# A change to a kernel

A Trainium2 kernel in raw Bass. Each change is traced through the code before it is run; then its result is given, and at the end why.

## The inputs

From the reference program:

~~~python
D_MODEL = 1024
BATCH = 1
SEQ = 256
DEPTH = 2
N_HEADS = 16
HEAD_DIM = D_MODEL // N_HEADS
Q_BLOCK = 128
POOL_WINDOWS = (2, 4, 8, 16)
N_POOL_GROUPS = len(POOL_WINDOWS)
POOL_CH = D_MODEL // N_POOL_GROUPS
N_EXPERTS = 32
N_EXPERT_GROUPS = 4
EXPERTS_PER_GROUP = N_EXPERTS // N_EXPERT_GROUPS
TOPK_GROUPS = 1
TOP_K = 2
D_FF_EXPERT = D_MODEL // 2
EXPERT_BLOCK = 256
N_MIXERS = 2
N_ATTN = (DEPTH + 1) // 2
N_POOL = DEPTH // 2
RMS_EPS = 1e-6
N_EVEN = (DEPTH + 1) // 2
N_ODD = DEPTH // 2
M_WIDTH = D_MODEL // 2
M_HEADS = 4
M_HEAD_DIM = M_WIDTH // M_HEADS
M_CONV = 4
QKV_BLOCK = 4
M_CHUNK = 64
S_WIDTH = D_MODEL // 2
S_GROUP = 16
S_GROUPS = S_WIDTH // S_GROUP
S_STATE = 64
DT_MIN = 1e-3
DT_MAX = 1e-1
IN_EVEN = 2 * M_WIDTH + S_WIDTH
MIX_EVEN = M_WIDTH + S_WIDTH
H_EXPAND = 128
H_HEADS = D_MODEL // H_EXPAND
H_WIDTH = H_HEADS * H_EXPAND
H_CHUNK = 64
IN_ODD = 4 * H_WIDTH
D_FF = -(-8 * D_MODEL // (3 * 256)) * 256
EPS = 1e-6
_drawn_inputs = setup_inputs
def setup_inputs(seed=0):
    out = dict(first_inputs(seed))
    for name, value in second_inputs(seed + 1).items():
        if name != "x":
            out[name + "_2"] = value
    return out
def setup_inputs(seed=0):
    import zlib
    import numpy as np
    out = dict(_drawn_inputs(seed))
    spreads = {}
    factors = {'ab_conv_b_2': 4.808,
     'ab_a_re_2': 200.0,
     'ab_b_glu_2': 27.221,
     'c_lb_raw_2': 7.749,
     'ab_a_im_2': 31.6,
     'ab_log_dt_2': 34.472,
     'ab_b_re_2': 43.696,
     'ab_b_im_2': 43.944,
     'ab_c_re_2': 43.12,
     'ab_c_im_2': 44.504}
    for name, (base, spread) in spreads.items():
        noise = np.random.default_rng([zlib.crc32(name.encode()), seed]).standard_normal(out[name].shape)
        drawn = base * np.exp(spread * noise) if base else spread * noise
        out[name] = __import__('jax').numpy.asarray(drawn.astype(out[name].dtype))
    for name, factor in factors.items():
        out[name] = (out[name] * factor).astype(out[name].dtype)
    return out
~~~

## The kernel

This version passes the check below. Parts that the changes do not touch are left out, as marked.

~~~python
from contextlib import ExitStack
import numpy as np
import concourse.bass as bass
from concourse import mybir
ALU = mybir.AluOpType
ACT = mybir.ActivationFunctionType
F32 = mybir.dt.float32
I32 = mybir.dt.int32
U32 = mybir.dt.uint32
AX = mybir.AxisListType
P = 128
D = 1024
# ... lines 13 to 20 left out
QUAD = P // SLOTS
FIRST_QUADS = N_EXPERTS // QUAD
MORE = 2 * S // SLOTS
QUADS = FIRST_QUADS + MORE // QUAD
# ... lines 25 to 34 left out
RING = 6
# ... lines 36 to 68 left out
class Chain:
    def __init__(self, eng, sem):
        self.eng, self.sem, self.n = eng, sem, 0
    def __call__(self, ins):
        self.n += 1
        ins.then_inc(self.sem, 1)
        self.eng.wait_ge(self.sem, self.n)
        return ins
class WeightRing:
    def __init__(self, buffer, landed, used):
# ... lines 79 to 81 left out
        self.total = [0] * RING
        self.next = 0
    def add(self, key, source, k, n, loads=1):
        slot = len(self.units) % RING
        self.total[slot] += 16 * loads
        self.units.append((key, source, k, n))
        self.landed_at.append(self.total[slot])
    def view(self, n, k, m):
        return self.buffer[:, n % RING, 0:k * m].rearrange("p (k m) -> p k m", k=k)
    def take(self, pe, key):
# ... lines 92 to 95 left out
        pe.wait_ge(self.landed[n % RING], self.landed_at[n])
# ... lines 97 to 99 left out
def build_program(nc, A, out, stages, probe):
    with ExitStack() as ctx:
# ... lines 102 to 106 left out
        ring_buffer = sb("ring_buffer", [P, RING, UNIT])
# ... lines 108 to 142 left out
        weights_landed = [sem(f"weights_landed{i}") for i in range(RING)]
        weights_used = sem("weights_used")
        stage_done = sem("stage_done")
        dve_step = sem("dve_step")
        ring = WeightRing(ring_buffer, weights_landed, weights_used)
# ... lines 148 to 155 left out
        def run_stages(name, eng):
            for n, f in enumerate(programs[name]):
                if n:
                    eng.wait_ge(stage_done, 4 * n)
                if f is not None:
                    f(eng)
                eng.drain().then_inc(stage_done, 1)
        def release(pe):
            pe.drain().then_inc(weights_used, 1)
        def stream_units(first, last):
            def f(sp):
                for n in range(first, last):
                    _, source, k, m = ring.units[n]
                    if n >= RING:
                        sp.wait_ge(weights_used, n - RING + 1)
                    sp.dma_start(ring.view(n, k, m), source).then_inc(weights_landed[n % RING], 16)
# ... lines 172 to 201 left out
        def conditioning(layer):
            n0 = len(ring.units)
            for c in range(12):
                ring.add(("ada", layer, c), columns(A["ada_w"][layer], 512 * c, 512), KD, 512)
            stream.append(stream_units(n0, len(ring.units)))
# ... lines 207 to 220 left out
            def pe_(pe):
# ... lines 222 to 224 left out
                for c in range(12):
# ... lines 226 to 231 left out
                    ins.then_inc(weights_used, 1)
# ... lines 233 to 306 left out
        def attention():
            w_in, w_o = A["attn_w_in"][0], A["attn_w_o"][0]
            n0 = len(ring.units)
# ... lines 310 to 314 left out
            stream.append(stream_units(n0, len(ring.units)))
# ... lines 316 to 359 left out
            def take_projection(eng, n, copy):
                eng.wait_ge(p_ready, n + 1)
# ... lines 362 to 519 left out
        quad_signals = [sem("quad_" + n) for n in (
            "picked", "weighted", "w_turned", "w_copied", "g_ready", "u_ready", "silu_done", "prod_done", "xa_ready",
            "xb_ready", "xa_taken", "xb_taken", "p_turned", "p_copied", "ya_ready", "yb_ready", "ya_taken", "yb_taken",
            "combined", "step")]
        def experts(layer):
# ... lines 525 to 552 left out
            quad_live = take(QUADS, dt=I32)
# ... lines 554 to 580 left out
            def route_dve(dve):
# ... lines 582 to 609 left out
                for t in range(TT):
                    for i in range(2):
                        ins = dve.tensor_scalar(hot[:, t, i, :], iota_e, chosen_f[:, t, i:i + 1], None, ALU.is_equal)
                v(ins)
                dve.tensor_tensor(member, hot[:, :, 0, :], hot[:, :, 1, :], ALU.add).then_inc(member_ready, 1)
                for t in range(TT):
                    for i in range(2):
                        v(dve.tensor_tensor_reduce(junk, hot[:, t, i, :], scores[:, t, :], 1.0, 0.0, ALU.mult, ALU.add,
                                                   raw_gate[:, t, i:i + 1]))
                v(dve.tensor_tensor(gate_sum, raw_gate[:, :, 0], raw_gate[:, :, 1], ALU.add))
                v(dve.reciprocal(gate_inv, gate_sum))
                v(dve.tensor_tensor(gate, raw_gate, gate_inv.unsqueeze(2).to_broadcast([P, TT, 2]), ALU.mult))
                dve.wait_ge(ranked, r0)
                count = ps[:, 1, 64:96]
                v(dve.tensor_scalar(n_more, count, float(SLOTS), None, ALU.is_gt))
                for j in range(2, S // SLOTS):
                    v(dve.scalar_tensor_tensor(out=n_more, in0=count, scalar=float(SLOTS * j), in1=n_more,
                                               op0=ALU.is_gt, op1=ALU.add))
                v(dve.tensor_tensor_scan(more_end, ones[:, 0:N_EXPERTS], n_more, 0.0, ALU.mult, ALU.add))
                v(dve.tensor_tensor(more_slot, more_end, n_more, ALU.subtract))
                v(dve.tensor_scalar(first_slot, iota_e, float(SLOTS), None, ALU.mult))
                v(dve.scalar_tensor_tensor(out=more_slot, in0=more_slot, scalar=float(SLOTS), in1=first_slot,
                                           op0=ALU.mult, op1=ALU.subtract))
                v(dve.tensor_scalar(more_slot, more_slot, float(SLOTS * (N_EXPERTS - 1)), None, ALU.add))
                rank = ps[:, 1, 0:TT * N_EXPERTS].rearrange("p (t e) -> p t e", t=TT)
                wide = [P, TT, N_EXPERTS]
                v(dve.tensor_scalar(beyond, rank, float(SLOTS), None, ALU.is_ge))
                v(dve.tensor_tensor(beyond, beyond, more_slot.unsqueeze(1).to_broadcast(wide), ALU.mult))
                v(dve.tensor_tensor(slot_of, rank, first_slot.unsqueeze(1).to_broadcast(wide), ALU.add))
                v(dve.tensor_tensor(slot_of, slot_of, beyond, ALU.add))
                for t in range(TT):
                    for i in range(2):
                        v(dve.tensor_tensor_reduce(junk, hot[:, t, i, :], slot_of[:, t, :], 1.0, 0.0, ALU.mult, ALU.add,
                                                   dest[:, t, i:i + 1]))
                shape = [P, MORE, N_EXPERTS]
                v(dve.tensor_tensor(ended, const("iota16").unsqueeze(2).to_broadcast(shape),
                                    more_end.unsqueeze(1).to_broadcast(shape), ALU.is_ge))
                v(dve.tensor_reduce(block_expert, ended, AX.X, ALU.add))
                v(dve.memset(quad_live, 1))
                dve.tensor_scalar(table[:, 0, :], block_expert, float(N_EXPERTS - 1), None, ALU.min)
                dve.tensor_scalar(quad_live[:, FIRST_QUADS:QUADS],
                                  block_expert.rearrange("p (q j) -> p q j", j=QUAD)[:, :, 0], float(N_EXPERTS), None, ALU.is_lt)
                v(dve.tensor_scalar(table[:, 1, :], block_expert, float(N_EXPERTS), None, ALU.is_lt))
                dve.memset(y, 0.0).then_inc(table_ready, 1)
            stage(route_pe, route_act, route_dve)
            n0, UNITS = len(ring.units), 2 * RING
            assert n0 >= RING
            base = list(ring.total)
            for i in range(QUADS):
                for u in range(UNITS):
                    ring.add(("moe", layer, i, u), None, 8, 512, loads=2)
            def load_experts(sp):
                def half(u, j, expert):
                    phase = u // 2
                    w = A[("exp_w1", "exp_w3", "exp_w2")[phase // 2]][layer]
                    k, n = (4, 512) if phase < 4 else (2, D)
                    rows = slice((phase % 2) * k * P, (phase % 2 + 1) * k * P)
                    source = w[bass.ds(expert, 1), rows, :].rearrange("a (k p) n -> p (a k) n", p=P)
                    return ring_buffer[:, (n0 + u) % RING, j * 2048:(j + 1) * 2048].rearrange("p (k n) -> p k n", k=k), source
                def load(u, j, i, expert, **cond):
                    if j == 0:
                        sp.wait_ge(weights_used, n0 + u - RING + 1 + UNITS * i)
                    to, source = half(u, j, expert)
                    sp.dma_start(to, source, **cond).then_inc(weights_landed[(n0 + u) % RING], 16)
                with sp.Fori(0, FIRST_QUADS) as i:
                    for u in range(UNITS):
                        for j in range(2):
                            load(u, j, i, QUAD * i + 2 * (u % 2) + j)
                sp.wait_ge(table_ready, r0)
                with sp.Fori(0, QUADS - FIRST_QUADS) as i:
                    at = [bass.ds(QUAD * i + j, 1) for j in range(QUAD)]
                    expert = [sp.value_load(table[0:1, 0, a], min_val=0, max_val=N_EXPERTS - 1) for a in at]
                    live = [sp.value_load(table[0:1, 1, a], min_val=0, max_val=1) for a in at]
                    for u in range(UNITS):
                        for j in range(2):
                            b = 2 * (u % 2) + j
                            load(u, j, i + FIRST_QUADS, expert[b], cond=(live[b] > 0))
            stream.append(load_experts)
            (picked, weighted, w_turned, w_copied, g_ready, u_ready, silu_done, prod_done, xa_ready, xb_ready, xa_taken,
             xb_taken, p_turned, p_copied, ya_ready, yb_ready, ya_taken, yb_taken, combined, quad_step) = quad_signals
# ... lines 690 to 695 stand in the diff
                        ins = pe.matmul(ps[:, BXA + k // 4, (k % 4) * P:(k % 4 + 1) * P], xn[:, t, k * P:(k + 1) * P],
                                        pick[:, t, :], start=(t == 0), stop=(t == TT - 1))
                        if n is not None and k == 0 and t == 0:
                            ins.then_inc(weights_used, 1)
                    if k == 3:
                        ins.then_inc(xa_ready, 1)
                ins.then_inc(xb_ready, 1)
            def quads_pe(pe):
                for b in range(4):
                    ins = pe.matmul(ps[:, b, :], ident, y[:, 0:512], start=True, stop=False, skip_group_check=True)
                ins.then_inc(combined, 1)
                pe.wait_ge(picked, j0 + 1)
                gather(pe, None)
                def unit(i, u):
                    slot = (n0 + u) % RING
                    pe.wait_ge(weights_landed[slot], base[slot] + 32 * (u // RING + 1) + 64 * i)
                    return [ring_buffer[:, slot, j * 2048:(j + 1) * 2048] for j in range(2)]
                def up(i, u0, bank, ready):
                    for phase in range(2):
                        halves = [w.rearrange("p (k n) -> p k n", k=4) for h in range(2) for w in unit(i, u0 + 2 * phase + h)]
                        for k in range(4):
                            for j in range(QUAD):
                                c = slice(SLOTS * j, SLOTS * j + SLOTS)
                                ins = pe.matmul(ps[c, bank, :], xgT[:, 4 * phase + k, c], halves[j][:, k, :],
                                                start=(phase == 0 and k == 0), stop=(phase == 1 and k == 3))
                                if k == 3 and (j == 1 or j == 3 and phase == 0):
                                    ins.then_inc(weights_used, 1)
                                if u0 == 4 and phase == k == j == 0:
                                    ins.then_inc(weights_used, 1)
                    ins.then_inc(ready, 1)
                def quad(i):
                    pe.wait_ge(weighted, j0 + i + 1)
                    pe.wait_ge(xa_taken, j0 + i + 1)
                    for t in range(TT):
                        ins = pe.transpose(ps[:, BXA, t * P:(t + 1) * P], pick_w[:, t, :], ident)
                    ins.then_inc(w_turned, 1)
                    pe.wait_ge(xb_taken, j0 + i + 1)
                    pe.wait_ge(yb_taken, j0 + i + 1)
                    up(i, 0, BG, g_ready)
                    pe.wait_ge(ya_taken, j0 + i + 1)
                    up(i, 4, BU, u_ready)
                    pe.wait_ge(w_copied, i0 + i + 1)
                    pe.wait_ge(picked, j0 + i + 2)
                    gather(pe, i)
                    pe.wait_ge(prod_done, i0 + i + 1)
                    for f in range(4):
                        ins = pe.transpose(ps[:, BG, f * P:(f + 1) * P], prod[:, f * P:(f + 1) * P], ident)
                    ins.then_inc(p_turned, 1)
                    pe.wait_ge(p_copied, i0 + i + 1)
                    for phase in range(2):
                        halves = [w.rearrange("p (k n) -> p k n", k=2) for h in range(2) for w in unit(i, 8 + 2 * phase + h)]
                        for half, (bank, ready) in enumerate(((BU, ya_ready), (BG, yb_ready))):
                            for k in range(2):
                                for j in range(QUAD):
                                    c = slice(SLOTS * j, SLOTS * j + SLOTS)
                                    ins = pe.matmul(ps[c, bank, :], prodT[:, 2 * phase + k, c],
                                                    halves[j][:, k, half * 512:(half + 1) * 512],
                                                    start=(phase == 0 and k == 0), stop=(phase == 1 and k == 1))
                                    if half == k == 1 and (j == 1 or j == 3 and phase == 0):
                                        ins.then_inc(weights_used, 1)
                            if phase:
                                ins.then_inc(ready, 1)
                    for half, taken in enumerate((ya_taken, yb_taken)):
                        pe.wait_ge(taken, j0 + i + 2)
                        for t in range(TT):
                            ins = pe.matmul(ps[:, 2 * half + t, :], pick_wT[:, t, :], y[:, half * 512:(half + 1) * 512],
                                            start=False, stop=False, skip_group_check=True)
                            if half == 0 and t == 0:
# ... lines 764 to 771 stand in the diff
                    return eng.activation(o, src, ACT.Identity, scale=G[:, k:k + 1], bias=H[:, k:k + 1])
                return eng.tensor_scalar(o, src, G[:, k:k + 1], H[:, k:k + 1], ALU.mult, ALU.add)
            def quads_act(act):
                act.wait_ge(xb_ready, j0 + 1)
                for k in range(4, 8):
                    ins = taken_x(act, 0, k, True)
# ... lines 778 to 784 stand in the diff
                    for k in range(4, 8):
                        ins = taken_x(act, i, k, True)
                    ins.then_inc(xb_taken, 1)
# ... lines 788 to 793 stand in the diff
                step0 = (4 + 5 * QUADS) * layer
                def step(ins, count):
                    ins.then_inc(quad_step, 1)
                    dve.wait_ge(quad_step, step0 + count)
                def build(count):
                    for n, a in enumerate((part, part2)):
                        step(dve.tensor_tensor(a, slot, dest[:, :, n:n + 1].to_broadcast(shape), ALU.is_equal), count + n + 1)
                    dve.tensor_tensor(pick, part, part2, ALU.add).then_inc(picked, 1)
                    for n, a in enumerate((part, part2)):
                        step(dve.tensor_tensor(a, a, gate[:, :, n:n + 1].to_broadcast(shape), ALU.mult), count + n + 3)
                    dve.tensor_tensor(pick_w, part, part2, ALU.add).then_inc(weighted, 1)
                build(0)
                dve.wait_ge(xa_ready, j0 + 1)
                for k in range(4):
                    ins = taken_x(dve, 0, k, False)
# ... lines 809 to 815 stand in the diff
                    count = 4 + 5 * i
                    step(dve.tensor_scalar(dest, dest, float(-P), None, ALU.add), count + 1)
                    dve.wait_ge(xb_ready, j0 + i + 1)
                    build(count + 1)
                    dve.wait_ge(silu_done, i0 + i + 1)
                    dve.wait_ge(u_ready, i0 + i + 1)
                    dve.tensor_tensor(prod, silu_g, ps[:, BU, :], ALU.mult).then_inc(prod_done, 1)
                    dve.wait_ge(xa_ready, j0 + i + 2)
                    for k in range(4):
                        ins = taken_x(dve, i, k, False)
                    ins.then_inc(xa_taken, 1)
                    dve.wait_ge(p_turned, i0 + i + 1)
# ... lines 828 to 833 stand in the diff
                g = gates[:, 1, :]
                for t in range(TT):
                    for half in range(2):
                        cols_ = slice(512 * half, 512 * half + 512)
                        v(dve.tensor_tensor(xn[:, t, cols_], ps[:, 2 * half + t, :], g[:, cols_], ALU.mult))
                        dve.tensor_tensor(x[:, t, cols_], x[:, t, cols_], xn[:, t, cols_], ALU.add)
            stage(None, None, add_dve)
        def pooling():
            ring.add(("pool_w",), A["pool_w"][0].rearrange("g (k p) e -> p (g k) e", p=P), KD, 256)
            stream.append(stream_units(len(ring.units) - 1, len(ring.units)))
            take = carve()
            PAD = 16
            sums = [take(2, PAD + S) for _ in range(2)]
            pooledT = take(KD, S)
            row_scale = take(D)
            scale_loaded, pooled, y_ready = sem("pool_scale_loaded"), sem("pool_pooled"), sem("pool_y_ready")
            def act_(act):
                act.dma_start(row_scale, A["pool_scale"][0].partition_broadcast(P)).then_inc(scale_loaded, 16)
            def pe_(pe):
                w = ring.take(pe, ("pool_w",))
                for g in range(4):
                    pe.wait_ge(pooled, g + 1)
                    for t in range(TT):
                        for k in range(2):
                            ins = pe.matmul(ps[:, 4 * (g % 2) + 2 * t + g // 2, 0:256], pooledT[:, 2 * g + k, t * P:(t + 1) * P],
                                            w[:, 2 * g + k, :], start=(k == 0), stop=(k == 1))
                    ins.then_inc(y_ready, 1)
                release(pe)
            def dve_(dve):
                v = chain["dve"]
                for s in sums:
                    dve.memset(s[:, :, 0:PAD], 0.0)
                for g, window in enumerate(WINDOWS):
                    h = hT[:, 2 * g:2 * g + 2, :]
                    v(dve.tensor_copy(sums[0][:, :, PAD:], h))
                    step, at = 1, 0
                    while step < window:
                        v(dve.tensor_tensor(sums[1 - at][:, :, PAD:], sums[at][:, :, PAD:],
                                            sums[at][:, :, PAD - step:PAD + S - step], ALU.add))
                        step, at = 2 * step, 1 - at
                    inverse = const("inverse_count")[:, g * S:(g + 1) * S]
                    v(dve.tensor_tensor(sums[at][:, :, PAD:], sums[at][:, :, PAD:],
                                        inverse.unsqueeze(1).to_broadcast([P, 2, S]), ALU.mult))
                    dve.tensor_tensor(pooledT[:, 2 * g:2 * g + 2, :], sums[at][:, :, PAD:], h, ALU.subtract).then_inc(pooled, 1)
                    dve.wait_ge(pooled, g + 1)
                dve.wait_ge(scale_loaded, 16)
                v(dve.tensor_tensor(row_scale, row_scale, gates[:, 0, :], ALU.mult))
                dve.wait_ge(y_ready, 4)
                for g in range(4):
                    for t in range(TT):
                        cols_ = slice(256 * g, 256 * g + 256)
                        v(dve.tensor_tensor(xn[:, t, cols_], ps[:, 4 * (g % 2) + 2 * t + g // 2, 0:256],
                                            row_scale[:, cols_], ALU.mult))
                        dve.tensor_tensor(x[:, t, cols_], x[:, t, cols_], xn[:, t, cols_], ALU.add)
            stage(pe_, act_, dve_)
        def final_norm():
            norm(None, turn=False)
            row_gain = carve()(D)
            loaded_g = sem("final_gain_loaded")
            def act_(act):
                act.dma_start(row_gain, A["norm_final_g"].partition_broadcast(P)).then_inc(loaded_g, 16)
            def dve_(dve):
                dve.wait_ge(loaded_g, 16)
                for t in range(TT):
                    dve.tensor_tensor(x[:, t, :], xn[:, t, :], row_gain, ALU.mult)
            stage(None, act_, dve_)
        residual_signals = [sem(f"residual_{n}") for n in ("gain_loaded", "summed", "meaned", "rooted")]
        def normed_residual(ready, ready0, gain_row):
            gain_loaded, summed, meaned, rooted = residual_signals
            u = uses["normed residual"]
            uses["normed residual"] += 1
            ssq, ms, rt, rstd = small[:, 8:12], small[:, 12:14], small[:, 14:16], small[:, 16:18]
            row_gain = hT[:, 0:4, :].rearrange("p k s -> p (k s)")
            def act_(act):
                act.wait_ge(ready, ready0 + 4)
                act.dma_start(row_gain, gain_row.partition_broadcast(P)).then_inc(gain_loaded, 16)
                for half in range(2):
                    for t in range(TT):
                        act.activation(xn[:, t, 512 * half:512 * half + 512], ps[:, 2 * half + t, :], ACT.Square,
                                       accum_out=ssq[:, 2 * half + t:2 * half + t + 1]).then_inc(summed, 1)
# ... lines 914 to 943 left out
        ffn_signals = [sem(f"ffn_{n}") for n in ("up_ready", "silu_done", "act_ready", "ready")]
        def feed_forward(layer):
# ... lines 946 to 950 left out
            n0 = len(ring.units)
# ... lines 952 to 956 left out
            stream.append(stream_units(n0, len(ring.units)))
# ... lines 958 to 960 left out
            up_ready, silu_done, act_ready, ready = ffn_signals
            f0 = FT * layer
            def pe_(pe):
                f = 0
                for c, n in chunks:
# ... lines 966 to 976 left out
                    pe.drain().then_inc(weights_used, 2)
# ... lines 978 to 989 left out
            def act_(act):
                for f in range(FT):
# ... lines 992 to 994 left out
                    act.activation(silu[:, f % 2, :], ps[:, f % 8, 0:S], ACT.Silu).then_inc(silu_done, 1)
                act_after(act)
            def dve_(dve):
                for f in range(FT):
                    dve.wait_ge(silu_done, f0 + f + 1)
# ... lines 1000 to 1007 left out
        def mixer_ab():
            norm(col("norm_g_2", 0, 8))
            n0 = len(ring.units)
# ... lines 1011 to 1015 left out
            stream.append(stream_units(n0, len(ring.units)))
# ... lines 1017 to 1480 left out
        def mixer_c():
            norm(col("norm_g_2", 32, 8))
            n0 = len(ring.units)
# ... lines 1484 to 1487 left out
            stream.append(stream_units(n0, len(ring.units)))
# ... lines 1489 to 1600 left out
            k_ready, k_taken, s_ready, s_taken, u_ready, states, o_ready, o_summed, o_taken = (
                sem("c_" + n) for n in ("k_ready", "k_taken", "s_ready", "s_taken", "u_ready", "states", "o_ready", "o_summed",
                                        "o_taken"))
            def heads_pe(pe):
# ... lines 1605 to 1615 left out
                def second(h):
# ... lines 1617 to 1624 left out
                    ins.then_inc(u_ready, 1)
# ... lines 1626 to 1643 left out
            def heads_act(act):
                for h in range(8):
                    act.wait_ge(k_ready, h + 1)
                    if h >= 2:
                        act.wait_ge(u_ready, h - 1)
# ... lines 1649 to 1660 left out
            def heads_dve(dve):
# ... lines 1662 to 1666 left out
                for h in range(8):
# ... lines 1668 to 1673 left out
                    dve.wait_ge(u_ready, h + 1)
# ... lines 1675 to 1777 left out
        if override is not None and name in override:
# ... lines 1779 to 1791 left out
~~~

## The check

Each version is built for the chip and then run in the instruction-level simulator with its race detector on. The run must end, and the outputs must be finite and agree with the reference within bounds. A version can fail by a data race, a semaphore race, a deadlock, NaN or inf, wrong values, a read of memory that it has not written, or a refusal by the build. The simulator fills memory that was never written with NaN and refuses most reads of bytes that still belong to an earlier tile.

## Change 1, to the kernel above

~~~diff
--- before.py
+++ after.py
@@ -690,6 +690,18 @@
             i0 = QUADS * layer
             j0 = (QUADS + 1) * layer
             BXA, BXB, BG, BU = 4, 5, 6, 7
+            def each_quad(eng, quad, signals, frees_units=False, steps=0):
+                with eng.Fori(0, QUADS) as i:
+                    live = eng.value_load(quad_live[0:1, bass.ds(i, 1)], min_val=0, max_val=1)
+                    with eng.If(live > 0):
+                        quad(i)
+                    with eng.Else():
+                        if frees_units:
+                            eng.drain().then_inc(weights_used, UNITS)
+                        for s in signals:
+                            eng.sem_inc(s, 1)
+                        if steps:
+                            eng.sem_inc(quad_step, steps)
             def gather(pe, n):
                 for k in range(KD):
                     for t in range(TT):
@@ -764,8 +776,8 @@
                                 ins.then_inc(weights_used, 1)
                     ins.then_inc(combined, 1)
                 ring.next += UNITS * QUADS
-                with pe.Fori(0, QUADS) as i:
-                    quad(i)
+                each_quad(pe, quad, (w_turned, g_ready, u_ready, xa_ready, xb_ready, p_turned, ya_ready, yb_ready, combined),
+                          frees_units=True)
             def taken_x(eng, i, k, on_act):
                 o, src = xgT[:, k, :], ps[:, BXA + k // 4, (k % 4) * P:(k % 4 + 1) * P]
                 if on_act:
@@ -778,7 +790,7 @@
                     if k == 4:
                         ins.then_inc(ya_taken, 1)
                 ins.then_inc(xb_taken, 1)
-                with act.Fori(0, QUADS) as i:
+                def quad(i):
                     act.wait_ge(g_ready, i0 + i + 1)
                     act.activation(silu_g, ps[:, BG, :], ACT.Silu).then_inc(silu_done, 1)
                     act.wait_ge(xb_ready, j0 + i + 2)
@@ -788,6 +800,7 @@
                     act.wait_ge(combined, j0 + i + 1)
                     act.wait_ge(ya_ready, i0 + i + 1)
                     act.copy(y[:, 0:512], ps[:, BU, :]).then_inc(ya_taken, 1)
+                each_quad(act, quad, (silu_done, xb_taken, ya_taken))
             def quads_dve(dve):
                 shape = [P, TT, P]
                 slot = const("iota").unsqueeze(1).to_broadcast(shape)
@@ -809,7 +822,7 @@
                     if k == 0:
                         ins.then_inc(yb_taken, 1)
                 ins.then_inc(xa_taken, 1)
-                with dve.Fori(0, QUADS) as i:
+                def quad(i):
                     dve.wait_ge(combined, j0 + i + 1)
                     dve.wait_ge(w_turned, i0 + i + 1)
                     dve.tensor_copy(pick_wT, ps[:, BXA, 0:2 * P].rearrange("p (t c) -> p t c", t=TT)).then_inc(w_copied, 1)
@@ -828,6 +841,7 @@
                     dve.tensor_copy(prodT, ps[:, BG, :].rearrange("p (f c) -> p f c", f=4)).then_inc(p_copied, 1)
                     dve.wait_ge(yb_ready, i0 + i + 1)
                     dve.tensor_copy(y[:, 512:1024], ps[:, BG, :]).then_inc(yb_taken, 1)
+                each_quad(dve, quad, (w_copied, prod_done, xa_taken, p_copied, yb_taken, picked, weighted), steps=5)
             stage(quads_pe, quads_act, quads_dve)
             def add_dve(dve):
                 v = chain["dve"]
~~~

### Trace

1. The diff, hunk by hunk.
 - Hunk 1 adds `each_quad`: a `Fori(0, QUADS)`, a `value_load` of `quad_live[0:1, i]`, an `If` that runs `quad(i)`, and an `Else` that adds 1 to each listed semaphore, optionally `UNITS` to `weights_used` behind a drain, and `steps` to `quad_step`.
 - Hunk 2: PE uses it with nine signals and `frees_units=True`.
 - Hunks 3 and 4: the ACT loop body becomes `quad`, with signals `silu_done, xb_taken, ya_taken`.
 - Hunks 5 and 6: the same for DVE, with seven signals and `steps=5`.
 - No buffer, bank or shape changes.

2. Constants. `QUAD * i + 2 * (u % 2) + j` addresses four blocks, so QUAD = 4 and SLOTS = 32. FIRST_QUADS = 32/4 = 8, MORE = 512/32 = 16, QUADS = 12, and UNITS = 2 * 6 = 12.

3. Who writes `quad_live` before the new reads? `v(dve.memset(quad_live, 1))` is waited on, then `dve.tensor_scalar(quad_live[:, FIRST_QUADS:QUADS], ...)` fills 8..11. That write carries no increment. The reads are in the next stage, which waits for `stage_done >= 4 * n`, and the DVE contribution is `eng.drain().then_inc(stage_done, 1)`. By the Trainium skill on PSUM, a drain waits for the engine to go fully idle. All three readers are ordered. The values are 0 or 1 in an I32 tile, within `max_val=1`, and the index runs 0..11 in 12 columns.

4. Is a dead quad really empty? `block_expert` counts the `more_end` values not above the block index, so it never falls as the index grows. If block 4q has value 32, blocks 4q+1..4q+3 do too. Quads 0..7 are always live, and after the first dead quad all are dead. Quad 11 is live only with at least 13 overflow blocks. The 512 picks over 32 experts average 16 each against 32 slots, so dead quads are to be expected. All three engines read the same flags and take the same branch.

5. Does the `Else` of PE add the right amount to `weights_used`? `up(i, 0)`: phase 0 gives j = 1 and 3, phase 1 gives j = 1, so 3. `up(i, 4)`: 3 plus 1 at phase = k = j = 0, so 4. `gather(pe, i)`: 1. Down projection: 2 + 1 = 3. Combine, half 0, t 0: 1. The sum is 12 = UNITS.

6. The other PE counts: `w_turned`, `g_ready`, `u_ready`, `xa_ready`, `xb_ready`, `p_turned`, `ya_ready`, `yb_ready` and `combined` each rise by 1 in a live quad, and all nine are listed. Combine increments `combined` once after both halves. The prelude adds the extra one that `j0 = (QUADS + 1) * layer` expects.

7. ACT in a live quad: silu adds 1 to `silu_done`, the takes add 1 to `xb_taken`, and the y copy adds 1 to `ya_taken`. DVE: `w_copied`, `picked`, `weighted`, `prod_done`, `xa_taken`, `p_copied` and `yb_taken` rise by 1 each. `quad_step` rises by 1 for `dest` plus 4 inside `build`, 5 in all. Both lists match, so totals leave no missing increment and no deadlock from counts.

8. Ring side. SP still loops over all quads. Its dead loads use `cond=(live[b] > 0)`; the `unit` waits of the former loop demanded their landing counts even when dead, so the conditional form is relied on to increment. PE now runs ahead by 12 units. Can a later real load overwrite a slot still being read? The drain in `Else` precedes the increment, so live matmuls are finished. Can a later `take` pass early? Its threshold `landed_at` is the sum of every increment up to that unit, and the next real load of that slot needs that unit released first. The wait needs every one, so this closes.

9. Values left by the last live quad. `gather(pe, i)` for the following quad is executed in quad i and taken by ACT and DVE in quad i. Combine of quad i also ends in quad i. Nothing remains pending for a dead quad to finish, and a skipped combine would have added nothing, since no token's `dest` lies there.

10. The boundary between the last live quad L and dead quad L+1, on ACT. The last live instruction is `act.copy(y[:, 0:512], ps[:, BU, :]).then_inc(ya_taken, 1)`. No wait follows it on ACT. Next come the back edge, `value_load`, the branch, and in `Else`: `for s in signals: eng.sem_inc(s, 1)`. With `frees_units=False` there is no drain.

11. Does `sem_inc` wait for the copy? The Trainium skill on PSUM says that semaphore operations are sequencer instructions, that the sequencer waits only for earlier ones to be dispatched, and that an increment on a trailing nop is not a completion signal. So the increments of L+1 may precede the completion of the copy of L. Whether `value_load` holds the sequencer until the engine is idle, the Trainium skill does not say; it reads `quad_live`, which does not depend on the copy.

12. Who waits on that count? PE in quad L: `pe.wait_ge(taken, j0 + i + 2)`. Take L = 8, layer 0: before the copy `ya_taken` is 1 + 8 = 9, and the wait is for 10. The copy gives 10, but so does the `sem_inc` of quad 9 while the copy is running. Quads 10 and 11 can add two more. PE can then run the combine matmul on `y[:, 0:512]` while ACT writes it. A ScalarE PSUM-to-SBUF copy of 512 elements is about (172 + 512)/1.2 = 570 ns, while a compare-and-branch is about 108 ns.

13. The same question on DVE. The last instruction is the copy to `y[:, 512:1024]` with `.then_inc(yb_taken, 1)`, unfollowed by a wait, then `sem_inc` on seven semaphores, `yb_taken` the fifth. PE's second wait, `yb_taken >= j0 + L + 2`, can be met by either increment. The formerly single loop had no such case: the next increment of `yb_taken` came only after `dve.wait_ge(combined, ...)`.

14. Do the other signals suffer? `silu_done` of L was consumed before ACT could pass `ya_ready`, since that needs `prod_done`. `p_copied` of L precedes `yb_ready`. `quad_step` is waited on in each step. `xb_taken` and `xa_taken` have no waiter left in L. On PE, `eng.drain()` stands first in the `Else`, so `combined` of L is complete before the next increments. Only the two y copies are exposed.

15. Weighing. Counts, flags, ring totals and accumulation all close. The tail copies do not: the `sem_inc` on `ya_taken` and `yb_taken` in the first dead quad is unordered with the copy's own increment, and PE's wait accepts either. The semaphore ambiguity comes first; the stale or concurrent read of `y` is its consequence. The remaining doubt is whether `value_load` or the loop orders the engine in a way not printed. The forecast is a semaphore race at the first dead quad.

Verdict before the run: it fails with a semaphore race (chance of passing: 36 in 100).

### Result

The version failed with a semaphore race.

~~~text
SemaphoreRace: Activation (I-4572) increments semaphore 145:quad_ya_taken from 10 to 11 and is not ordered after PE (I-1980)'s wait for it >= 10, which can be met by Activation (I-4568) (incremented it to 10) and also by this update: on hardware the wait may pass after either.
~~~

## Trying a fix

Steps 10 to 13 found this. The message's wait for at least 10 fits `j0 + i + 2` in quad 8; I-4572, raising `quad_ya_taken` to 11, is quad 9's `sem_inc`. Each y copy's increment must be waited for before its engine leaves `quad`, on ACT and on DVE alike.

~~~diff
--- before.py
+++ after.py
@@ -801,4 +801,5 @@
                     act.wait_ge(ya_ready, i0 + i + 1)
                     act.copy(y[:, 0:512], ps[:, BU, :]).then_inc(ya_taken, 1)
+                    act.wait_ge(ya_taken, j0 + i + 2)
                 each_quad(act, quad, (silu_done, xb_taken, ya_taken))
             def quads_dve(dve):
@@ -842,4 +843,5 @@
                     dve.wait_ge(yb_ready, i0 + i + 1)
                     dve.tensor_copy(y[:, 512:1024], ps[:, BG, :]).then_inc(yb_taken, 1)
+                    dve.wait_ge(yb_taken, j0 + i + 2)
                 each_quad(dve, quad, (w_copied, prod_done, xa_taken, p_copied, yb_taken, picked, weighted), steps=5)
             stage(quads_pe, quads_act, quads_dve)
~~~

The prelude adds 1 and each quad 1, so `j0 + i + 2` is reached by the engine's own copy and cannot deadlock. Every later `sem_inc` then follows the increments that PE's wait counted. No count or space total changes. The other signals are ordered by PE's later waits inside the live quad. What remains is a second fault around the conditional loads or the bulk increment of `weights_used`, which the first race may have hidden. Chance of passing: 79 in 100.

The patched version passed the check.

The run confirms that waiting for each y copy before leaving `quad` satisfies the checker; it was not run on a chip. The patch cures the fault on ACT. The DVE wait mends the same slip, but no run tested it alone. Dead quads still skip their work. What is given up is that each engine holds its next `value_load` and branch until its copy is complete, in live quads with a live successor too. The fix's sentence that PE's later waits order the other signals is too wide: DVE waits for `silu_done` and for its own `quad_step`, and the last counts of `xa_taken`, `xb_taken` and `weighted` have no waiter left in the last live quad.

## Why change 1 failed

The deciding rule, in the Trainium skill on PSUM, is that sequencer semaphore operations wait only for dispatch, while an increment attached to an engine instruction fires on its completion. An increment that could meet a wait in place of one that the wait counted is safe only when it follows that wait or the increments it counted. Before the change, `act.wait_ge(combined, j0 + i + 1)` kept the next `ya_taken` increment behind PE's wait. A chip could therefore let PE read `y` during the copy.

The trace in hindsight. Steps 10 to 12 decided it. Step 13's same fault on `yb_taken` was not reported; the patched version waits there too.

Step 8 is false in "PE now runs ahead by 12 units". The `Else` has no landing wait, so with quads 9, 10 and 11 dead PE can release 3 * 12 = 36 units early. The patched version keeps that and passes. Step 8's other premise is that a conditional load not taken still increments. The patched run bears it out: later waits on the ring count those loads in `self.total`, and the run ends.

The result settles step 11's doubt for the checker: `value_load` and the back edge did not order the copy before the increment.

To carry over. When a skipped branch makes up semaphore counts for a loop body, check each made-up semaphore for a completion increment of the preceding live trip that may still be pending, above all that of the last engine instruction. If another engine still waits for it, a bare sequencer increment can stand in for it. The made-up increment must then follow that completion increment, for instance through a drain or a wait, or follow the other engine's wait, as the next copy's increment did through `combined` before the change.
